# A change to a kernel

A Trainium2 kernel in Tile for eight cores. Each change is traced through the code before it is run; then its result is given, and at the end why.

## The inputs

From the reference program:

~~~python
D_MODEL = 2048
BATCH = 1
SEQ = 512
DEPTH = 1
ATT_HEADS = 8
ATT_HEAD_DIM = 128
ATT_WIDTH = ATT_HEADS * ATT_HEAD_DIM
DILATION_PATTERNS = ((128, 1), (512, 4), (2048, 16))
BLOCK = 128
MLSTM_HEADS = 4
MLSTM_HEAD_DIM = 256
MLSTM_WIDTH = MLSTM_HEADS * MLSTM_HEAD_DIM
MLSTM_CHUNK = 64
CONV_WIDTH = 4
NORM_EPS = 1e-6
IN_SPLITS = (ATT_WIDTH,) * 4 + (MLSTM_WIDTH,) * 5 + (2 * MLSTM_HEADS, D_MODEL, D_MODEL)
IN_COLS = sum(IN_SPLITS)
kernel_name = 'hybrid_dilated_attn_mlstm_block'
_drawn_inputs = setup_float32
def setup_float32(seed: int = 0) -> dict:
    key = jax.random.key(0)
    ks = jax.random.split(key, 16)
    nrm = jax.random.normal
    f32 = jnp.float32
    x = nrm(ks[0], (BATCH, SEQ, D_MODEL), f32)
    c = nrm(ks[1], (BATCH, D_MODEL), f32)
    norm_gain = 1.0 + 0.02 * nrm(ks[2], (DEPTH, D_MODEL), f32)
    w_ada = nrm(ks[3], (DEPTH, D_MODEL, 3 * D_MODEL), f32) * (0.5 * D_MODEL ** -0.5)
    b_ada = 0.02 * nrm(ks[4], (DEPTH, 3 * D_MODEL), f32)
    w_in = nrm(ks[5], (DEPTH, D_MODEL, IN_COLS), f32) * (D_MODEL ** -0.5)
    b_i = 0.1 * nrm(ks[6], (DEPTH, MLSTM_HEADS), f32)
    b_f = jnp.linspace(3.0, 6.0, MLSTM_HEADS, dtype=f32)[None] + 0.1 * nrm(ks[7], (DEPTH, MLSTM_HEADS), f32)
    b_gate_if = jnp.concatenate([b_i, b_f], axis=-1)
    conv_w = nrm(ks[8], (DEPTH, CONV_WIDTH, 2 * MLSTM_WIDTH), f32) * (CONV_WIDTH ** -0.5)
    conv_b = 0.02 * nrm(ks[9], (DEPTH, 2 * MLSTM_WIDTH), f32)
    mlstm_norm_gain = 1.0 + 0.02 * nrm(ks[10], (DEPTH, MLSTM_WIDTH), f32)
    w_proj_attn = nrm(ks[11], (DEPTH, ATT_WIDTH, D_MODEL), f32) * (ATT_WIDTH ** -0.5)
    w_proj_mlstm = nrm(ks[12], (DEPTH, MLSTM_WIDTH, D_MODEL), f32) * (MLSTM_WIDTH ** -0.5)
    w_out = nrm(ks[13], (DEPTH, D_MODEL, D_MODEL), f32) * (D_MODEL ** -0.5)
    final_gain = 1.0 + 0.02 * nrm(ks[14], (D_MODEL,), f32)
    return {'x': x, 'c': c, 'norm_gain': norm_gain, 'w_ada': w_ada, 'b_ada': b_ada, 'w_in': w_in,
            'b_gate_if': b_gate_if, 'conv_w': conv_w, 'conv_b': conv_b,
            'mlstm_norm_gain': mlstm_norm_gain, 'w_proj_attn': w_proj_attn,
            'w_proj_mlstm': w_proj_mlstm, 'w_out': w_out, 'final_gain': final_gain}
def setup_float32(seed=0):
    import zlib
    import numpy as np
    out = dict(_drawn_inputs(seed))
    spreads = {}
    factors = {'norm_gain': 8.0,
     'b_ada': 3.777,
     'conv_b': 200.0,
     'mlstm_norm_gain': 105.792,
     'final_gain': 19.955}
    for name, (base, spread) in spreads.items():
        noise = np.random.default_rng([zlib.crc32(name.encode()), seed]).standard_normal(out[name].shape)
        drawn = base * np.exp(spread * noise) if base else spread * noise
        out[name] = __import__('jax').numpy.asarray(drawn.astype(out[name].dtype))
    for name, factor in factors.items():
        out[name] = (out[name] * factor).astype(out[name].dtype)
    return out
def setup_inputs():
    return {k: jnp.asarray(v).astype(jnp.bfloat16) for k, v in setup_float32(0).items()}
~~~

## The kernel

This version passes the check below. Parts that the changes do not touch are left out, as marked.

~~~python
import numpy as np
import concourse.bass as bass
from concourse import mybir
from concourse.libnrt import ArmIdentity, PhysicalAddress, get_dma_mask_from_physical
BF = mybir.dt.bfloat16
F32 = mybir.dt.float32
ACT = mybir.ActivationFunctionType
ALU = mybir.AluOpType
AX = mybir.AxisListType
GROUPS = [list(range(8))]
# ... lines 11 to 17 stand in the diff
    ident_np = np.eye(128, dtype=np.float32)
    c_i = np.arange(512)[None, :]
    p_i = np.arange(128)[:, None]
    delta = 384 + p_i - c_i
    cnt = ((delta >= 0) & (delta <= 128)).astype(np.float32)
    cnt += ((delta >= 0) & (delta % 4 == 0)).astype(np.float32)
# ... lines 24 to 35 left out
    x, cvec, w_ada, w_in = ins["x"], ins["c"], ins["w_ada"], ins["w_in"]
    import contextlib
    st = contextlib.ExitStack()
    with st:
        cp = st.enter_context(tc.sbuf_pool(name="const", bufs=1))
        wp = st.enter_context(tc.sbuf_pool(name="wring", bufs=14))
        RS = [128, 16, 264]
        wk = st.enter_context(tc.sbuf_pool(name="work", bufs=2))
        ps = st.enter_context(tc.psum_pool(name="ps", bufs=5))
        pa = st.enter_context(tc.psum_pool(name="pa", bufs=3))
        big = []
        def load(out, in_, depth=3):
            d = nc.sync.dma_start(out=out, in_=in_)
            if len(big) >= depth:
                tc.add_manual_dep(
                    d.ins, big[-depth].ins.name,
                    mybir.DependencyInfo(mybir.DependencyClass.Sync, mybir.DependencyReason.DATA),
                    reason="queue depth")
            big.append(d)
            return d
        def small(out, in_):
            return nc.scalar.dma_start(out=out, in_=in_)
        ET = mybir.EngineType
        xr = wk.tile([128, 1024], BF, name="xr", tag="y", bufs=3)
# ... lines 60 to 66 stand in the diff
        for i in range(2):
# ... lines 68 to 97 stand in the diff
        nc.gpsimd.memset(crow[:], 0.0)
        bif = cp.tile([128, 8], BF, name="bif")
        identf = cp.tile([128, 128], F32, name="identf")
        slope = cp.tile([128, 2], F32, name="slope")
        tri = cp.tile([128, 128], BF, name="tri")
        lcnt_t = cp.tile([128, 512], F32, name="lcnt", tag="uall")
        smalls = [
            lambda: nc.sync.dma_start(out=crow[0:4, :].rearrange("k (q c) -> k q c", q=2),
                                      in_=ins["conv_w"][0].rearrange("k (q c) -> k q c", q=2)[:, :, bass.ds(pair * 256, 256)]),
            lambda: nc.sync.dma_start(out=crow[4:5, :].rearrange("k (q c) -> k q c", q=2),
                                      in_=ins["conv_b"].rearrange("k (q c) -> k q c", q=2)[:, :, bass.ds(pair * 256, 256)]),
            lambda: nc.sync.dma_start(out=crow[5:6, 0:256], in_=ins["mlstm_norm_gain"][:, bass.ds(pair * 256, 256)]),
            lambda: nc.sync.dma_start(out=slope[:], in_=c_slope[bass.ds(pair, 1), :, :].rearrange("a p c -> (a p) c")),
            lambda: nc.sync.dma_start(out=lcnt_t[:], in_=c_lcnt[:, :]),
            lambda: nc.sync.dma_start(out=bif[:], in_=ins["b_gate_if"][0:1, :].partition_broadcast(128)),
            lambda: nc.sync.dma_start(out=tri[:], in_=c_tri[:, :]),
            lambda: nc.sync.dma_start(out=identf[:], in_=c_identf[:, :]),
        ]
        def mid():
            if smalls:
                smalls.pop(0)()
        wv = w_in[0].rearrange("(kt p) c -> p kt c", p=128)
        offs = [pair * 256 + role * 4096,
# ... lines 121 to 131 stand in the diff
            return load(pieces[j][:, qq * 4:(qq + 1) * 4, 0:256], wv[:, qq * 4:(qq + 1) * 4, bass.ds(offs[j], 256)])
        def load_piece(j):
            t = wp.tile(RS, BF, name=f"win{j}", tag="w")
            if j == 2:
                nc.sync.dma_start(out=t[:, :, 256:264], in_=wv[:, :, 9216:9224])
            for hh in range(2):
# ... lines 138 to 161 stand in the diff
            for _ in range(n):
                nc.tensor.matmul(wps[:], lhsT=wz[:, 0:128], rhs=wz[:], start=True, stop=True)
        with tc.manual_schedule(engines={ET.PE, ET.Activation, ET.DVE, ET.Pool, ET.SP}):
            nc.vector.memset(wz[:], 0.0)
            nc.gpsimd.memset(neghalf[:], -0.5)
            with tc.collective(replica_groups=GROUPS, shared_outs=[*yall, modall[:]], sems=NQ + 1) as cc:
                def send_h(q):
                    return cc.remote_dma_broadcast_einops(
                        yall[q].rearrange("p r k t -> p r (k t)"),
                        yT[:, q * 4:(q + 1) * 4, :].rearrange("p k t -> p (k t)"),
                        remote_sem=cc.sems[q], repeat="R p f -> S p R f")
                nc.scalar.activation(out=y[:, 0:512], in_=xr[:, 0:512], func=ACT.Square, accum_out=ss[:, 0:1])
                nc.vector.scalar_tensor_tensor(out=y[:, 512:1024], in0=xr[:, 512:1024], scalar=1.0,
                                               in1=xr[:, 512:1024], op0=ALU.mult, op1=ALU.mult, accum_out=ss[:, 1:2])
                warm(4)
                ssq = pa.tile([128, 1], F32, name="ssq", tag="pa")
                for i in range(2):
                    nc.tensor.matmul(ssq[:], lhsT=pairs[:], rhs=ss[:, i:i + 1], start=(i == 0), stop=(i == 1))
                nc.scalar.activation(out=rstd[:], in_=ssq[:], func=ACT.Sqrt, scale=1.0 / 2048, bias=epsc[:])
                nc.vector.reciprocal(rstd[:], rstd[:])
                nc.scalar.activation(out=y[:, 512:1024], in_=xr[:, 512:1024], func=ACT.Copy, scale=rstd[:])
                nc.vector.tensor_scalar(out=y[:, 0:512], in0=xr[:, 0:512], scalar1=rstd[:], scalar2=None, op0=ALU.mult)
                def trans(src, dst):
                    for g in range(2):
                        tp = ps.tile([128, 4, 128], BF, name="tp", tag="mm")
                        for k in range(4):
                            j = g * 4 + k
# ... lines 189 to 197 stand in the diff
                        for k in range(2):
# ... lines 199 to 210 stand in the diff
                nc.vector.tensor_copy(pcol[:], pcol_ps[:])
                nc.vector.tensor_copy(modb[:], pcol[:, 16:64])
# ... lines 213 to 234 stand in the diff
                fps = []
                for i in range(4):
# ... lines 237 to 243 stand in the diff
                                                    scalar2=modS[:, k:k + 1], op0=ALU.mult, op1=ALU.add)
                        else:
                            nc.scalar.activation(out=hT[:, k, :].rearrange("p (r t) -> p r t", t=64), in_=yall[q][:, :, k % 4, :], func=ACT.Identity, scale=modA[:, k:k + 1],
                                                 bias=modS[:, k:k + 1])
                    for i in range(4):
                        for k in range(q * 4, q * 4 + 4):
                            nc.tensor.matmul(fps[i][:], lhsT=pieces[i // 2][:, k, (i % 2) * 128:(i % 2) * 128 + 128],
                                             rhs=hT[:, k, :], start=(k == 0), stop=(k == 15))
                first = []
                first_t = cp.tile([128, 4, 512], BF, name="first_t", tag="gall")
                for i in range(4):
                    t = first_t[:, i, :]
                    nc.scalar.copy(t, fps[i][:])
                    first.append(t)
            ccol_ps = pa.tile([128, 4, 6], BF, name="ccol_ps", tag="pa")
# ... lines 259 to 280 stand in the diff
                nc.tensor.matmul(p[:], lhsT=piece[:, k, c0:c0 + 128], rhs=hT[:, k, :], start=(k == 0), stop=(k == 15))
            return p
        def projN(piece, tt, n):
            p = ps.tile([128, n], F32, name="pn", tag="mm")
            for k in range(16):
# ... lines 286 to 293 stand in the diff
            for m in range(16):
                for k in range(2):
                    nc.tensor.matmul(mg_ps[:, m:m + 1], lhsT=wa[2][:, k, m * 128:(m + 1) * 128], rhs=ct[:, k:k + 1],
# ... lines 297 to 305 stand in the diff
            with tc.sbuf_pool(name="attn", bufs=1) as ap, tc.sbuf_pool(name="attn2", bufs=2) as ap2:
                delta_t = ap.tile([128, 512], F32, name="delta")
                nc.gpsimd.iota(delta_t[:], [[-1, 512]], base=384, channel_multiplier=1,
                               allow_small_or_imprecise_dtypes=True)
                bias = []
                for h in range(2):
                    b = ap.tile([128, 512], F32, name=f"bias{h}")
                    nc.vector.scalar_tensor_tensor(out=b[:], in0=delta_t[:], scalar=slope[:, h:h + 1], in1=lcnt_t[:],
                                                   op0=ALU.mult, op1=ALU.add)
                    bias.append(b)
                sz = []
                qT, kT = first[0:2], first[2:4]
                vt = ap.tile([128, 4, 256], BF, name="vt")
                for tt in range(4):
                    nc.scalar.copy(vt[:, tt, :], projN(pieces[2], tt, 256)[:])
                mg_gemv()
                PT = []
                for h in range(2):
                    pt = ap.tile([128, 4, 512], BF, name=f"PT{h}")
                    PT.append(pt)
                    for tt in range(4):
                        n = (tt + 1) * 128
                        sp = pa.tile([128, n], F32, name="sp", tag="pa")
# ... lines 329 to 331 left out
                        nc.vector.scalar_tensor_tensor(out=sm[:], in0=sp[:], scalar=128.0 ** -0.5,
                                                       in1=bias[h][:, 512 - n:512], op0=ALU.mult, op1=ALU.add)
                        nm = ap2.tile([128, 1], F32, name="nm", tag="nm")
                        nc.vector.tensor_reduce(out=nm[:], in_=sm[:], axis=AX.X, op=ALU.max, negate=True)
                        pr = ap2.tile([128, n], BF, name="pr", tag="pr")
                        den = ap2.tile([128, 1], F32, name="den", tag="den")
                        nc.scalar.activation(out=pr[:], in_=sm[:], func=ACT.Exp, bias=nm[:], accum_out=den[:])
                        rd = ap2.tile([128, 1], F32, name="rd", tag="rd")
                        nc.vector.reciprocal(rd[:], den[:])
                        pn = ap2.tile([128, n], BF, name="pn2", tag="pn2")
                        nc.vector.tensor_scalar(out=pn[:], in0=pr[:], scalar1=rd[:], scalar2=0.5,
                                                op0=ALU.mult, op1=ALU.mult)
                        tp = pa.tile([128, tt + 1, 128], BF, name="ptp", tag="pa")
                        for s in range(tt + 1):
                            nc.tensor.transpose(tp[:, s, :], pn[:, s * 128:(s + 1) * 128], identb[:])
                        nc.vector.tensor_copy(pt[:, 0:tt + 1, tt * 128:(tt + 1) * 128], tp[:])
                for h in range(2):
                    p = projT(pieces[3], h * 128)
                    th = ap.tile([128, 512], BF, name=f"th{h}")
                    nc.scalar.activation(out=th[:], in_=p[:], func=ACT.Tanh, scale=0.5)
                    s = ap.tile([128, 512], BF, name=f"sz{h}")
                    nc.vector.scalar_tensor_tensor(out=s[:], in0=th[:], scalar=1.0, in1=p[:], op0=ALU.add, op1=ALU.mult)
                    sz.append(s)
                for h in range(2):
                    op = pa.tile([128, 512], F32, name="op", tag="pa")
# ... lines 357 to 368 stand in the diff
                ones1 = mp.tile([1, 128], F32, name="ones1")
                nc.gpsimd.memset(ones1[:], 1.0)
                onesr = mp.tile([1, 512], F32, name="onesr")
                nc.gpsimd.memset(onesr[:], 1.0)
                va = mp.tile([128, 4, 257], BF, name="va")
                nc.gpsimd.memset(va[:, :, 256:257], 1.0)
                qk = []
                def conv(i):
                    p = first[i]
                    acc = mp2.tile([128, 512], F32, name="acc", tag="acc")
                    nc.scalar.activation(out=acc[:], in_=p[:], func=ACT.Identity, scale=ccol[:, i, 3:4], bias=ccol[:, i, 4:5])
                    for d in range(1, 4):
                        nc.vector.scalar_tensor_tensor(out=acc[:, d:], in0=p[:, 0:512 - d], scalar=ccol[:, i, 3 - d:4 - d],
                                                       in1=acc[:, d:], op0=ALU.mult, op1=ALU.add)
                    th = mp2.tile([128, 512], BF, name="cth", tag="cth")
                    nc.scalar.activation(out=th[:], in_=acc[:], func=ACT.Tanh, scale=0.5)
                    t = mp.tile([128, 512], BF, name=f"qk{i}")
                    nc.vector.scalar_tensor_tensor(out=t[:], in0=th[:], scalar=1.0, in1=acc[:], op0=ALU.add, op1=ALU.mult)
                    qk.append(t)
# ... lines 388 to 390 left out
                for tt in range(4):
                    p = projN(pieces[2], tt, 264)
                    nc.scalar.copy(va[:, tt, 0:256], p[:, 0:256])
                    nc.vector.tensor_tensor(out=ifs[:, tt, :], in0=p[:, 256:264], in1=bif[:], op=ALU.add)
                ig = mp.tile([128, 4], F32, name="ig")
                fg = mp.tile([128, 4], F32, name="fg")
                nc.vector.tensor_copy(ig[:].rearrange("p (a b) -> p a b", b=1), ifs[:, :, bass.ds(pair, 1)])
                nc.vector.tensor_copy(fg[:].rearrange("p (a b) -> p a b", b=1), ifs[:, :, bass.ds(pair + 4, 1)])
                ab = mp.tile([128, 4], F32, name="ab")
                nc.vector.scalar_tensor_tensor(out=ab[:], in0=fg[:], scalar=-1.0, in1=fg[:], op0=ALU.mult, op1=ALU.max)
# ... lines 401 to 462 left out
                for tt in range(4):
                    nump = pa.tile([128, 257], F32, name="nump", tag="pa")
# ... lines 465 to 467 left out
                    nc.scalar.activation(out=r2[:, tt:tt + 1], in_=nump[:, 256:257], func=ACT.Abs, scale=2.0)
                    nc.vector.scalar_tensor_tensor(out=g[:, tt, :], in0=to[:, tt, :], scalar=1.0, in1=nump[:, 0:256],
                                                   op0=ALU.add, op1=ALU.mult)
# ... lines 471 to 474 left out
                nc.vector.reciprocal(rv[:], rv[:])
                t1 = mp.tile([128, 4], F32, name="t1")
                nc.vector.tensor_tensor(out=t1[:].rearrange("p (a b) -> p a b", b=1), in0=mv[:, :, 1:2],
                                        in1=rv[:].rearrange("p (a b) -> p a b", b=1), op=ALU.mult)
                nc.vector.tensor_tensor(out=t1[:], in0=t1[:], in1=rv[:], op=ALU.mult)
                nc.vector.tensor_scalar(out=t1[:], in0=t1[:], scalar1=EPS, scalar2=None, op0=ALU.add)
                nc.gpsimd.tensor_tensor(out=t1[:], in0=t1[:], in1=neghalf[:], op=ALU.pow)
                nc.vector.tensor_tensor(out=t1[:], in0=t1[:], in1=rv[:], op=ALU.mult)
                hz = mp.tile([128, 4, 256], BF, name="hz")
                for tt in range(4):
                    p = projN(pieces[4], tt, 256)
                    th = mp2.tile([128, 256], BF, name="zth", tag="zth")
                    nc.scalar.activation(out=th[:], in_=p[:], func=ACT.Tanh, scale=0.5)
                    sz = mp2.tile([128, 256], BF, name="szm", tag="szm")
                    nc.vector.scalar_tensor_tensor(out=sz[:], in0=th[:], scalar=1.0, in1=p[:], op0=ALU.add, op1=ALU.mult)
                    hn = mp2.tile([128, 256], BF, name="hn", tag="hn")
                    nc.vector.tensor_scalar(out=hn[:], in0=g[:, tt, :], scalar1=mv[:, tt, 0:1], scalar2=t1[:, tt:tt + 1],
                                            op0=ALU.subtract, op1=ALU.mult)
                    nc.vector.tensor_tensor(out=hz[:, tt, :], in0=hn[:], in1=sz[:], op=ALU.mult)
                for c in range(2):
# ... lines 495 to 518 stand in the diff
        with tc.collective(replica_groups=GROUPS, shared_outs=[mgall[:]], sems=1) as cc:
# ... lines 520 to 618 stand in the diff
~~~

## The check

Each version is built for the chip and then run in the instruction-level simulator with its race detector on. The run must end, and the outputs must be finite and agree with the reference within bounds. A version can fail by a data race, a semaphore race, a deadlock, NaN or inf, wrong values, a read of memory that it has not written, or a refusal by the build. The simulator fills memory that was never written with NaN and refuses most reads of bytes that still belong to an earlier tile. Tile gives a tile its slot at its first write; tiles of one tag take their slots in the order in which the code first writes them, while other ready work may be reordered; a deadlock over slots is found when the kernel is built.

## Change 1, to the kernel above

~~~diff
--- before.py
+++ after.py
@@ -11,7 +11,9 @@
 EPS = 1e-6
 def input_shard_spec():
     every = ("core_a", "core_b", "hbm")
-    return {"x": (None, every, None), "c": (None, every), "w_ada": (None, every, None)}
+    return {"x": (None, ("core_a", "core_b"), None), "c": (None, every), "w_ada": (None, every, None),
+            "w_proj_attn": (None, None, "hbm"), "w_proj_mlstm": (None, None, "hbm"), "w_out": (None, None, "hbm"),
+            "final_gain": ("hbm",)}
 def kernel(tc, ins, outs):
     nc = tc.nc
     import ml_dtypes
@@ -60,7 +62,7 @@
         ct = cp.tile([128, 2], BF, name="ct")
         identb = cp.tile([128, 128], BF, name="identb")
         pairs = cp.tile([128, 128], F32, name="pairs")
-        prow = cp.tile([80, 128], BF, name="prow")
+        prow = cp.tile([72, 128], BF, name="prow")
         wa_view = w_ada[0].rearrange("(p k) c -> p k c", k=2)
         wa = []
         yall = []
@@ -68,30 +70,31 @@
             t = wp.tile(RS, BF, name=f"yall{i}", tag="w")
             v = t[:].rearrange("p a b -> p (a b)")[:, 0:4096].rearrange("p (q r k t) -> p q r k t", q=2, r=8, k=4)
             yall += [v[:, 0], v[:, 1]]
-        def load_wa(i, n):
-            t = wp.tile(RS, BF, name=f"wa{i}", tag="w")
-            v = t[:].rearrange("p a b -> p (a b)")[:, 0:4096].rearrange("p (k c) -> p k c", k=2)
-            for hh in range(n):
-                m = 2048 // n
-                load(v[:, :, hh * m:(hh + 1) * m], wa_view[:, :, i * 2048 + hh * m:i * 2048 + (hh + 1) * m], depth=4)
-            wa.append(v)
+        def load_wa(i, n, hh):
+            if hh == 0:
+                t = wp.tile(RS, BF, name=f"wa{i}", tag="w")
+                wa.append(t[:].rearrange("p a b -> p (a b)")[:, 0:4096].rearrange("p (k c) -> p k c", k=2))
+            m = 2048 // n
+            load(wa[i][:, :, hh * m:(hh + 1) * m], wa_view[:, :, i * 2048 + hh * m:i * 2048 + (hh + 1) * m], depth=4)
         epsc = cp.tile([128, 1], F32, name="epsc")
         junk = cp.tile([128, 1], F32, name="junk")
         with tc.manual_schedule(engines={ET.SP, ET.Activation, ET.DVE}):
             nc.vector.memset(epsc[:], EPS)
             nc.scalar.activation(out=junk[:], in_=epsc[:], func=ACT.Sqrt)
-            nc.sync.dma_start(out=xr[:], in_=x[0].rearrange("t (h f) -> (t h) f", h=2))
+            load_wa(0, 2, 0)
+            pid = nc.partition_id()
+            pair = nc.s_assert_within(pid >> 1, 0, 3)
+            role = nc.s_assert_within(pid & 1, 0, 1)
+            nc.sync.dma_start(out=xr[:], in_=x[0][bass.ds(role * 64, 64), :].rearrange("t (h f) -> (t h) f", h=2))
             nc.sync.dma_start(out=ct[:], in_=cvec[0].rearrange("(p k) -> p k", k=2))
             small(pairs[:], c_pairs[:, :])
             small(identb[:], c_identb[:, :])
-            load_wa(0, 2)
+            load_wa(0, 2, 1)
             nc.sync.dma_start(out=prow[0:16, :], in_=ins["norm_gain"][0].rearrange("(a b) -> a b", b=128))
             nc.sync.dma_start(out=prow[16:64, :], in_=ins["b_ada"][0].rearrange("(a b) -> a b", b=128))
-            nc.sync.dma_start(out=prow[64:80, :], in_=ins["final_gain"].rearrange("(a b) -> a b", b=128))
-            load_wa(1, 2)
-            pid = nc.partition_id()
-            pair = nc.s_assert_within(pid >> 1, 0, 3)
-            role = nc.s_assert_within(pid & 1, 0, 1)
+            nc.sync.dma_start(out=prow[64:72, :], in_=ins["final_gain"].rearrange("(a b) -> a b", b=128))
+            load_wa(1, 2, 0)
+            load_wa(1, 2, 1)
             sw_index = {e: role for e in (ET.PE, ET.Activation, ET.DVE, ET.Pool)}
             tc.switch_hint(sw_index, 2, label="role")
         crow = cp.tile([6, 512], BF, name="crow")
@@ -121,11 +124,10 @@
                 pair * 256 + 1024 + role * 4096,
                 pair * 256 + 2048 + role * 4096,
                 pair * 256 + 3072 + role * 4096,
-                (pair * 512 + 9224) * (1 - role) + (pair * 256 + 8192) * role,
-                (pair * 512 + 9480) * (1 - role) + (pair * 512 + 11528) * role,
-                pair * 512 + 11272]
-        offs[4] = pair * 512 + 9224 - role * (pair * 256 + 1032)
-        offs[5] = pair * 512 + 9480 + role * 2048
+                pair * 256 + 9224 - role * 1032,
+                pair * 256 + 10248,
+                pair * 256 + 11272,
+                pair * 256 + 12296]
         offs = [nc.s_assert_within(o, 0, 13320 - 256) for o in offs]
         pieces = [wp.tile(RS, BF, name=f"win{j}", tag="w") for j in range(2)]
         def load_q(j, qq):
@@ -138,24 +140,23 @@
                 load(t[:, hh * 8:(hh + 1) * 8, 0:256], wv[:, hh * 8:(hh + 1) * 8, bass.ds(offs[j], 256)])
                 mid()
             pieces.append(t)
-        with tc.manual_schedule(engines={ET.SP}):
-            load_q(0, 0)
         hT = cp.tile([128, 16, 512], BF, name="hT", tag="hT")
         NQ = 4
         ss = cp.tile([128, 2], F32, name="ss")
         rstd = cp.tile([128, 1], F32, name="rstd")
         neghalf = cp.tile([128, 4], F32, name="neghalf")
-        pcol = cp.tile([128, 80], F32, name="pcol")
+        pcol = cp.tile([128, 72], F32, name="pcol")
         modsh = cp.tile([128, 32], F32, name="modsh")
         modall = cp.tile([128, 8, 32], F32, name="modall")
         mods = cp.tile([128, 32], F32, name="mods")
         modb = cp.tile([128, 48], F32, name="modb")
         modS = mods[:, 0:16]
         modA = mods[:, 16:32]
-        xTm = cp.tile([128, 16, 64], BF, name="xTm")
+        xTm = cp.tile([128, 8, 128], BF, name="xTm")
         y = wk.tile([128, 1024], BF, name="yrow", tag="y", bufs=3)
+        xh = wk.tile([128, 1024], BF, name="xh", tag="y", bufs=3)
         yT = wk.tile([128, 16, 64], BF, name="yT", tag="y", bufs=3)
-        wz = cp.tile([128, 512], BF, name="wz")
+        wz = cp.tile([128, 512], BF, name="wz", tag="gall")
         ccol = cp.tile([128, 4, 6], F32, name="ccol")
         def warm(n):
             wps = ps.tile([128, 512], F32, name="warm_ps", tag="mm")
@@ -189,9 +190,15 @@
                             nc.tensor.transpose(tp[:, k, :], src[:, j * 128:(j + 1) * 128], identb[:])
                         v = tp[:].rearrange("p k (t h) -> p h k t", h=2)
                         nc.vector.tensor_copy(dst[:, g * 4:g * 4 + 4, :], v[:, 0])
-                        nc.scalar.copy(dst[:, 8 + g * 4:12 + g * 4, :], v[:, 1])
-                trans(y, yT)
+                        last = nc.scalar.copy(dst[:, 8 + g * 4:12 + g * 4, :], v[:, 1])
+                    return last
+                last = trans(y, yT)
+                def after(d, ins_):
+                    tc.add_manual_dep(d.ins, ins_.ins.name,
+                                      mybir.DependencyInfo(mybir.DependencyClass.Sync, mybir.DependencyReason.DATA),
+                                      reason="the broadcast goes first")
                 incs = [send_h(0)]
+                after(load_q(0, 0), last)
                 mod_ps = pa.tile([128, 32], F32, name="mod_ps", tag="pa")
                 def gemv(m0, m1):
                     for m in range(m0, m1):
@@ -199,12 +206,11 @@
                             nc.tensor.matmul(mod_ps[:, m:m + 1], lhsT=wa[m // 16][:, k, (m % 16) * 128:(m % 16 + 1) * 128],
                                              rhs=ct[:, k:k + 1], start=(k == 0), stop=(k == 1))
                 gemv(0, 8)
-                trans(xr, xTm)
                 warm(4)
                 gemv(8, 16)
                 warm(4)
-                pcol_ps = pa.tile([128, 80], BF, name="pcol_ps", tag="pa")
-                nc.tensor.transpose(pcol_ps[:], prow[:], identb[0:80, 0:80])
+                pcol_ps = pa.tile([128, 72], BF, name="pcol_ps", tag="pa")
+                nc.tensor.transpose(pcol_ps[:], prow[:], identb[0:72, 0:72])
                 gemv(16, 24)
                 warm(4)
                 gemv(24, 32)
@@ -213,22 +219,22 @@
                 nc.vector.tensor_scalar(out=modb[:, 16:32], in0=modb[:, 16:32], scalar1=1.0, scalar2=None, op0=ALU.add)
                 modc = nc.vector.tensor_copy(modsh[:], mod_ps[:])
                 minc = cc.remote_dma_broadcast_einops(modall[:], modsh[:], remote_sem=cc.sems[NQ], repeat="R p f -> S p R f")
-                for q in range(1, NQ):
-                    incs.append(send_h(q))
-                d = load_q(1, 0)
-                tc.add_manual_dep(d.ins, modc.ins.name,
-                                  mybir.DependencyInfo(mybir.DependencyClass.Sync, mybir.DependencyReason.DATA),
-                                  reason="the broadcast goes first")
+                after(load_q(1, 0), modc)
                 for qq in range(1, 4):
                     for j in range(2):
                         load_q(j, qq)
                         mid()
                 load_piece(2)
-                load_wa(2, 2)
-                for j in range(3, 7):
+                load(xh[:], x[0][:, bass.ds(role * 1024, 1024)])
+                load_wa(2, 2, 0)
+                load_wa(2, 2, 1)
+                for j in range(3, 8):
                     load_piece(j)
                 warm(8)
                 cc.wait_inc(cc.sems[NQ], minc, acquire=[modall[:]])
+                cc.wait_inc(cc.sems[0], incs[0], acquire=[yall[0]])
+                for q in range(1, NQ):
+                    incs.append(send_h(q))
                 nc.vector.tensor_reduce(out=mods[:], in_=modall[:].rearrange("p r c -> p c r"), axis=AX.X, op=ALU.add)
                 nc.vector.tensor_tensor(out=mods[:], in0=mods[:], in1=modb[:, 0:32], op=ALU.add)
                 nc.vector.tensor_tensor(out=modA, in0=modA, in1=pcol[:, 0:16], op=ALU.mult)
@@ -237,7 +243,8 @@
                     fp = ps.tile([128, 512], F32, name="pj", tag="mm")
                     fps.append(fp)
                 for q in range(NQ):
-                    cc.wait_inc(cc.sems[q], incs[q], acquire=[yall[q]])
+                    if q:
+                        cc.wait_inc(cc.sems[q], incs[q], acquire=[yall[q]])
                     for k in range(q * 4, q * 4 + 4):
                         if k % 4 != 3:
                             nc.vector.tensor_scalar(out=hT[:, k, :].rearrange("p (r t) -> p r t", t=64), in0=yall[q][:, :, k % 4, :], scalar1=modA[:, k:k + 1],
@@ -259,22 +266,26 @@
             for i in range(4):
                 nc.tensor.transpose(ccol_ps[:, i, :], crow[:, i * 128:(i + 1) * 128], identb[0:6, 0:6])
             nc.vector.tensor_copy(ccol[:], ccol_ps[:])
+            for g in range(2):
+                tp = ps.tile([128, 4, 128], BF, name="xtp", tag="mm")
+                for k in range(4):
+                    nc.tensor.transpose(tp[:, k, :], xh[:, (g * 4 + k) * 128:(g * 4 + k + 1) * 128], identb[:])
+                nc.vector.tensor_copy(xTm[:, g * 4:g * 4 + 4, :], tp[:])
         wpa = ins["w_proj_attn"][0].rearrange("(kt p) c -> p kt c", p=128)
         wpm = ins["w_proj_mlstm"][0].rearrange("(kt p) c -> p kt c", p=128)
         wo = ins["w_out"][0].rearrange("(kt p) c -> p kt c", p=128)
         wproj, wout = [], []
-        for j in range(8):
+        for j in range(4):
             t = wp.tile(RS, BF, name=f"wpr{j}", tag="w")
             load(t[:, 0:8, 0:256], wpa[:, :, j * 256:(j + 1) * 256])
             load(t[:, 8:16, 0:256], wpm[:, :, j * 256:(j + 1) * 256])
             wproj.append(t)
-        def load_wout(j, pool, tag):
-            t = pool.tile(RS, BF, name=f"wou{j}", tag=tag)
+        for j in range(4):
+            t = wp.tile(RS, BF, name=f"wou{j}", tag="w")
             for hh in range(2):
-                load(t[:, hh * 8:(hh + 1) * 8, 0:256], wo[:, hh * 8:(hh + 1) * 8, j * 256:(j + 1) * 256])
+                load(t[:, hh * 8:(hh + 1) * 8, 0:256],
+                     wo[:, bass.ds(role * 8 if hh == 0 else 8 - role * 8, 8), j * 256:(j + 1) * 256])
             wout.append(t)
-        for j in range(6):
-            load_wout(j, wp, "w")
         def projT(piece, c0):
             p = ps.tile([128, 512], F32, name="pj", tag="mm")
             for k in range(16):
@@ -286,8 +297,8 @@
                 nc.tensor.matmul(p[:], lhsT=hT[:, k, tt * 128:(tt + 1) * 128], rhs=piece[:, k, 0:n],
                                  start=(k == 0), stop=(k == 15))
             return p
-        u = cp.tile([128, 8, 2, 64], BF, name="u")
-        gsh = cp.tile([128, 8, 6, 64], BF, name="gsh")
+        u = cp.tile([128, 4, 2, 2, 128], BF, name="u")
+        gsh = cp.tile([128, 4, 2, 3, 128], BF, name="gsh")
         mgsh = cp.tile([128, 16], F32, name="mgsh")
         def mg_gemv():
             mg_ps = pa.tile([128, 16], F32, name="mg_ps", tag="pa")
@@ -297,9 +308,9 @@
                                      start=(k == 0), stop=(k == 1))
             nc.vector.tensor_copy(mgsh[:], mg_ps[:])
         def gate_tiles(lst):
-            for slot, (pc, c0) in enumerate(lst):
+            for half, slot, pc, c0 in lst:
                 p = projT(pieces[pc], c0)
-                nc.scalar.activation(out=gsh[:, :, slot, :], in_=p[:].rearrange("p (s t) -> p s t", t=64),
+                nc.scalar.activation(out=gsh[:, :, half, slot, :], in_=p[:].rearrange("p (g t) -> p g t", t=128),
                                      func=ACT.Tanh, scale=0.5)
         for arm_role in tc.Switch(sw_index, 2, hint="role"):
           if arm_role == 0:
@@ -357,12 +368,13 @@
                     for s in range(4):
                         nc.tensor.matmul(op[:, s * 128:512], lhsT=vt[:, s, h * 128:(h + 1) * 128],
                                          rhs=PT[h][:, s, s * 128:512], start=(s == 0), stop=(s == 3))
-                    nc.vector.tensor_tensor(out=u[:, :, h, :], in0=op[:].rearrange("p (s t) -> p s t", t=64),
-                                            in1=sz[h][:].rearrange("p (s t) -> p s t", t=64), op=ALU.mult)
-                gate_tiles([(4, 0), (4, 128), (5, 0), (5, 128), (6, 0), (6, 128)])
+                    nc.vector.tensor_tensor(out=u[:, :, 0, h, :], in0=op[:].rearrange("p (g t) -> p g t", t=128),
+                                            in1=sz[h][:].rearrange("p (g t) -> p g t", t=128), op=ALU.mult)
+                    nc.vector.tensor_copy(u[:, :, 1, h, :], u[:, :, 0, h, :])
+                gate_tiles([(0, 0, 4, 0), (0, 1, 4, 128), (1, 0, 5, 0), (1, 1, 5, 128), (0, 2, 6, 0), (1, 2, 7, 0)])
           else:
             with tc.sbuf_pool(name="ml", bufs=1) as mp, tc.sbuf_pool(name="ml2", bufs=2) as mp2:
-                nc.gpsimd.memset(gsh[:, :, 2:6, :], 0.0)
+                nc.gpsimd.memset(gsh[:, :, :, 1:3, :], 0.0)
                 hg = mp.tile([128, 2], F32, name="hg")
                 nc.vector.tensor_scalar(out=hg[:].rearrange("p (a b) -> p a b", b=1), in0=ccol[:, 0:2, 5:6], scalar1=0.5,
                                         scalar2=None, op0=ALU.mult)
@@ -495,24 +507,23 @@
                     tp = pa.tile([128, 512], BF, name="utp", tag="pa")
                     for tt in range(4):
                         nc.tensor.transpose(tp[:, tt * 128:(tt + 1) * 128], hz[:, tt, c * 128:(c + 1) * 128], identb[:])
-                    nc.vector.tensor_scalar(out=u[:, :, c, :], in0=tp[:].rearrange("p (s t) -> p s t", t=64),
+                    nc.vector.tensor_scalar(out=u[:, :, 0, c, :], in0=tp[:].rearrange("p (g t) -> p g t", t=128),
                                             scalar1=hg[:, c:c + 1], scalar2=None, op0=ALU.mult)
-                gate_tiles([(5, 0), (5, 128)])
+                    nc.vector.tensor_copy(u[:, :, 1, c, :], u[:, :, 0, c, :])
+                gate_tiles([(0, 0, 6, 128), (1, 0, 7, 128)])
         lp = st.enter_context(tc.sbuf_pool(name="latep", bufs=1))
-        for j in range(6, 8):
-            load_wout(j, lp, f"w{j}")
-        uall = cp.tile([128, 8, 2, 64], BF, name="uall", tag="uall")
+        uall = cp.tile([128, 8, 2, 128], BF, name="uall", tag="uall")
         with tc.collective(replica_groups=GROUPS, shared_outs=[uall[:]], sems=1) as cc:
             (r,) = cc.sems
             inc = cc.remote_dma_broadcast_einops(uall[:].rearrange("p r c t -> p r (c t)"),
-                                                 u[:].rearrange("p s c t -> p s (c t)"),
+                                                 u[:].rearrange("p g h c t -> p (g h) (c t)"),
                                                  remote_sem=r, rearrange="R p S f -> S p R f")
             cc.wait_inc(r, inc, acquire=[uall[:]])
-        gall = cp.tile([128, 8, 6, 64], BF, name="gall", tag="gall")
+        gall = cp.tile([128, 8, 3, 128], BF, name="gall", tag="gall")
         with tc.collective(replica_groups=GROUPS, shared_outs=[gall[:]], sems=1) as cc:
             (r,) = cc.sems
             inc = cc.remote_dma_broadcast_einops(gall[:].rearrange("p r c t -> p r (c t)"),
-                                                 gsh[:].rearrange("p s c t -> p s (c t)"),
+                                                 gsh[:].rearrange("p g h c t -> p (g h) (c t)"),
                                                  remote_sem=r, rearrange="R p S f -> S p R f")
             cc.wait_inc(r, inc, acquire=[gall[:]])
         mgall = cp.tile([128, 8, 16], F32, name="mgall")
@@ -520,99 +531,117 @@
             (r,) = cc.sems
             inc = cc.remote_dma_broadcast_einops(mgall[:], mgsh[:], remote_sem=r, repeat="R p f -> S p R f")
             cc.wait_inc(r, inc, acquire=[mgall[:]])
-        gcol = cp.tile([128, 16], F32, name="gcol")
-        nc.vector.tensor_reduce(out=gcol[:], in_=mgall[:].rearrange("p r c -> p c r"), axis=AX.X, op=ALU.add)
-        nc.vector.tensor_tensor(out=gcol[:], in0=gcol[:], in1=pcol[:, 48:64], op=ALU.add)
+        gcol = cp.tile([128, 8], F32, name="gcol")
+        nc.vector.tensor_reduce(out=gcol[:], in_=mgall[:, :, bass.ds(role * 8, 8)].rearrange("p r c -> p c r"),
+                                axis=AX.X, op=ALU.add)
+        nc.vector.tensor_tensor(out=gcol[:], in0=gcol[:], in1=modb[:, bass.ds(role * 8 + 32, 8)], op=ALU.add)
         nc.vector.tensor_scalar(out=gcol[:], in0=gcol[:], scalar1=0.5, scalar2=None, op0=ALU.mult)
-        late = lp.tile([128, 4, 1024], BF, name="late")
-        mT = late[:, 0, :].rearrange("p (a b) -> p a b", b=64)
-        for q in range(4):
-            ya = ps.tile([128, 4, 64], F32, name="ya", tag="mm")
-            yb = ps.tile([128, 4, 64], F32, name="yb", tag="mm")
-            for which, yp in ((0, ya), (1, yb)):
-                for d in range(4):
-                    dt = q * 4 + d
-                    w = wproj[dt // 2]
-                    c0 = (dt % 2) * 128
-                    for k in range(8):
-                        nc.tensor.matmul(yp[:, d, :], lhsT=w[:, which * 8 + k, c0:c0 + 128],
-                                         rhs=uall[:, 2 * (k // 2) + which, k % 2, :], start=(k == 0), stop=(k == 7))
-            gf = gall[:].rearrange("p r c t -> p (r c t)")
-            mm = wk.tile([128, 2, 256], F32, name="mm3", tag="y", bufs=3)
-            nc.vector.scalar_tensor_tensor(out=mm[:, 0, :], in0=gf[:, q * 768:q * 768 + 256], scalar=1.0,
-                                           in1=ya[:].rearrange("p a b -> p (a b)"), op0=ALU.add, op1=ALU.mult)
-            nc.vector.scalar_tensor_tensor(out=mm[:, 1, :], in0=gf[:, q * 768 + 256:q * 768 + 512], scalar=1.0,
-                                           in1=yb[:].rearrange("p a b -> p (a b)"), op0=ALU.add, op1=ALU.mult)
-            m1 = mm[:, 0, :].rearrange("p (a b) -> p a b", b=64)
-            m2 = mm[:, 1, :].rearrange("p (a b) -> p a b", b=64)
-            nc.vector.tensor_tensor(out=mT[:, q * 4:(q + 1) * 4, :], in0=m1, in1=m2, op=ALU.add)
-        onec = cp.tile([128, 1], BF, name="onec")
-        nc.vector.memset(onec[:], 1.0)
-        ssp = pa.tile([128, 1], F32, name="ssp", tag="pa")
-        wf = late[:, 1, :].rearrange("p (a b) -> p a b", b=64)
-        sq = late[:, 2, :].rearrange("p (a b) -> p a b", b=64)
-        nc.scalar.activation(out=junk[:], in_=gcol[:, 0:1], func=ACT.Sqrt, scale=0.0, bias=epsc[:])
-        for c0, n in ((0, 4), (4, 4), (8, 4), (12, 3), (15, 1)):
-            op = ps.tile([128, n, 64], F32, name="opj", tag="mm")
-            for d in range(n):
-                dt = c0 + d
-                w = wout[dt // 2]
-                cc0 = (dt % 2) * 128
-                for k in range(16):
-                    nc.tensor.matmul(op[:, d, :], lhsT=w[:, k, cc0:cc0 + 128], rhs=mT[:, k, :], start=(k == 0), stop=(k == 15))
-            rr = wk.tile([128, n, 64], F32, name="rr", tag="y", bufs=3)
-            for d in range(n):
-                nc.vector.scalar_tensor_tensor(out=rr[:, d, :], in0=op[:, d, :], scalar=gcol[:, c0 + d:c0 + d + 1],
-                                               in1=xTm[:, c0 + d, :], op0=ALU.mult, op1=ALU.add)
-            nc.scalar.activation(out=sq[:, c0:c0 + n, :], in_=rr[:], func=ACT.Square)
-            if c0 < 12:
-                for d in range(n):
-                    nc.scalar.activation(out=wf[:, c0 + d, :], in_=rr[:, d, :], func=ACT.Copy,
-                                         scale=pcol[:, 64 + c0 + d:65 + c0 + d])
-            else:
-                nc.vector.tensor_tensor(out=wf[:, c0:c0 + n, :], in0=rr[:],
-                                        in1=pcol[:, 64 + c0:64 + c0 + n].unsqueeze(2).to_broadcast([128, n, 64]),
-                                        op=ALU.mult)
-        for half in range(2):
-            for dt in range(16):
-                nc.tensor.matmul(ssp[half * 64:(half + 1) * 64, :], lhsT=sq[:, dt, :], rhs=onec[:], start=(dt == 0), stop=(dt == 15))
-        rs = cp.tile([128, 1], F32, name="rs")
-        nc.scalar.activation(out=rs[:], in_=ssp[:], func=ACT.Sqrt, scale=1.0 / 2048, bias=epsc[:])
-        nc.vector.reciprocal(rs[:], rs[:])
-        fin = late[:, 3, :]
-        for g in range(2):
-            tp = ps.tile([128, 4, 128], BF, name="ftp", tag="mm")
-            for half in range(2):
-                for k in range(4):
-                    dt = half * 8 + g * 4 + k
-                    nc.tensor.transpose(tp[half * 64:(half + 1) * 64, k, :], wf[:, dt, :], identb[:])
-            if g == 0:
-                nc.vector.tensor_scalar(out=fin[:, 0:512], in0=tp[:].rearrange("p a b -> p (a b)"), scalar1=rs[:], scalar2=None, op0=ALU.mult)
-            else:
-                nc.scalar.activation(out=fin[:, 512:1024], in_=tp[:].rearrange("p a b -> p (a b)"), func=ACT.Copy, scale=rs[:])
-        every = cp.tile([128, 8, 1024], BF, name="every", tag="hT")
         phys_of = {}
         for k in range(256):
             a = ArmIdentity(k, n=256)
             phys_of[(a.node_id_4, a.logical)] = k % 128
-        with tc.collective(replica_groups=GROUPS, shared_outs=[every[:]], sems=1) as cc:
+        def bits(m):
+            return bin(m).count("1")
+        mT = lp.tile([128, 2, 4, 128], BF, name="mT")
+        pT = lp.tile([128, 2, 4, 128], BF, name="pT")
+        gf = gall[:].rearrange("p r c t -> p (r c t)").rearrange("p (a f) -> p a f", f=768)
+        with tc.collective(replica_groups=GROUPS, shared_outs=[pT[:]], sems=2) as cc:
+            for q in range(2):
+                ya = ps.tile([128, 4, 128], F32, name="ya", tag="mm")
+                yb = ps.tile([128, 4, 128], F32, name="yb", tag="mm")
+                for which, yp in ((0, ya), (1, yb)):
+                    for d in range(4):
+                        dt = q * 4 + d
+                        w = wproj[dt // 2]
+                        c0 = (dt % 2) * 128
+                        for k in range(8):
+                            nc.tensor.matmul(yp[:, d, :], lhsT=w[:, which * 8 + k, c0:c0 + 128],
+                                             rhs=uall[:, 2 * (k // 2) + which, k % 2, :], start=(k == 0), stop=(k == 7))
+                mm = lp.tile([128, 2, 512], F32, name=f"mm{q}")
+                for which, yp in ((0, ya), (1, yb)):
+                    nc.vector.scalar_tensor_tensor(out=mm[:, which, :].rearrange("p (a f) -> p a f", a=2),
+                                                   in0=gf[:, 2 * q:2 * q + 2, which * 256:which * 256 + 256], scalar=1.0,
+                                                   in1=yp[:].rearrange("p (a b) t -> p a (b t)", a=2),
+                                                   op0=ALU.add, op1=ALU.mult)
+                nc.vector.tensor_tensor(out=mT[:, q].rearrange("p k t -> p (k t)"), in0=mm[:, 0, :], in1=mm[:, 1, :], op=ALU.add)
+                for arm in tc.SwitchCoreId([ET.Pool], n=256):
+                    rank = arm.logical % 8
+                    other = phys_of[(arm.node_id_4, arm.logical - rank + (rank ^ 1))]
+                    dst = PhysicalAddress.from_phys(other, node_id=arm.node_id_4)
+                    cc.remote_dma(pT[:, q].rearrange("p k t -> p (k t)"), mT[:, q].rearrange("p k t -> p (k t)"),
+                                  remote_sem=cc.sems[q], pid=dst.pnc, routing_id=dst.rid,
+                                  dma_engine_mask=get_dma_mask_from_physical(arm.pa.phys, other))
+                    cc.wait_inc(cc.sems[q], bits(get_dma_mask_from_physical(other, arm.pa.phys)), acquire=[pT[:, q]])
+        onec = cp.tile([128, 1], BF, name="onec")
+        nc.vector.memset(onec[:], 1.0)
+        nc.scalar.activation(out=junk[:], in_=gcol[:, 0:1], func=ACT.Sqrt, scale=0.0, bias=epsc[:])
+        ssp = pa.tile([128, 1], F32, name="ssp", tag="pa")
+        sq = lp.tile([128, 8, 128], BF, name="sq")
+        wf = lp.tile([128, 8, 128], BF, name="wf")
+        fin = lp.tile([128, 1026], BF, name="fin")
+        every = lp.tile([128, 8, 1026], BF, name="every")
+        ops = [ps.tile([128, 4, 128], F32, name=f"opj{i}", tag="mm") for i in range(2)]
+        def wout_mm(dts, ks):
+            for dt in dts:
+                for k in ks:
+                    src = mT if k < 8 else pT
+                    nc.tensor.matmul(ops[dt // 4][:, dt % 4, :], lhsT=wout[dt // 2][:, k, (dt % 2) * 128:(dt % 2) * 128 + 128],
+                                     rhs=src[:, (k % 8) // 4, k % 4, :], start=(k == 0 and dt % 4 == 0),
+                                     stop=(k == 15 and dt % 4 == 3))
+        wout_mm(range(8), range(0, 4))
+        wout_mm(range(4), range(8, 12))
+        wout_mm(range(4, 8), range(8, 12))
+        with tc.collective(replica_groups=GROUPS, shared_outs=[every[:]], sems=1, alternate_barrier_sems=True) as cc:
             (r,) = cc.sems
-            for arm in tc.SwitchCoreId([ET.Pool], n=256):
-                rank = arm.logical % 8
-                base = arm.logical - rank
-                root = phys_of[(arm.node_id_4, base)]
-                if rank == 0:
-                    cc.wait_entry_barrier(synchronizes=[every[:]])
-                    total = sum(bin(get_dma_mask_from_physical(phys_of[(arm.node_id_4, base + j)], root)).count("1")
-                                for j in range(1, 8))
-                    cc.wait_inc(r, total, acquire=[every[:]])
-                else:
-                    dst = PhysicalAddress.from_phys(root, node_id=arm.node_id_4)
-                    cc.remote_dma(every[:, rank, :], fin, remote_sem=r, pid=dst.pnc, routing_id=dst.rid,
-                                  dma_engine_mask=get_dma_mask_from_physical(arm.pa.phys, root))
-        ov = outs[0][0].rearrange("(r t) (h f) -> h t r f", t=64, h=2)
-        nc.sync.dma_start(out=ov[0][:, 0, :], in_=fin[0:64, :])
-        nc.scalar.dma_start(out=ov[1][:, 0, :], in_=fin[64:128, :])
+            for q in range(2):
+                wout_mm(range(q * 4, q * 4 + 4), range(4, 8))
+                wout_mm(range(q * 4, q * 4 + 4), range(12, 16))
+                rr = lp.tile([128, 4, 128], F32, name=f"rr{q}")
+                for d in range(4):
+                    dt = q * 4 + d
+                    nc.vector.scalar_tensor_tensor(out=rr[:, d, :], in0=ops[q][:, d, :], scalar=gcol[:, dt:dt + 1],
+                                                   in1=xTm[:, dt, :], op0=ALU.mult, op1=ALU.add)
+                nc.scalar.activation(out=sq[:, q * 4:q * 4 + 4, :], in_=rr[:], func=ACT.Square)
+                nc.vector.tensor_tensor(out=wf[:, q * 4:q * 4 + 4, :], in0=rr[:],
+                                        in1=pcol[:, 64 + q * 4:68 + q * 4].unsqueeze(2).to_broadcast([128, 4, 128]), op=ALU.mult)
+                for dt in range(q * 4, q * 4 + 4):
+                    nc.tensor.matmul(ssp[:], lhsT=sq[:, dt, :], rhs=onec[:], start=(dt == 0), stop=(dt == 7))
+                tp = ps.tile([128, 4, 128], BF, name="ftp", tag="mm")
+                for k in range(4):
+                    nc.tensor.transpose(tp[:, k, :], wf[:, q * 4 + k, :], identb[:])
+                nc.scalar.copy(fin[:, q * 512:(q + 1) * 512], tp[:].rearrange("p a b -> p (a b)"))
+                if q:
+                    nc.vector.tensor_copy(fin[:, 1024:1026].bitcast(F32), ssp[:])
+                lo, hi = q * 512, (q * 514 + 512)
+                for arm in tc.SwitchCoreId([ET.Pool], n=256):
+                    rank = arm.logical % 8
+                    base = arm.logical - rank
+                    root = phys_of[(arm.node_id_4, base)]
+                    if rank == 0:
+                        if q == 0:
+                            cc.wait_entry_barrier(synchronizes=[every[:]])
+                        else:
+                            total = 2 * sum(bits(get_dma_mask_from_physical(phys_of[(arm.node_id_4, base + j)], root))
+                                            for j in range(1, 8))
+                            cc.wait_inc(r, total, acquire=[every[:]])
+                    else:
+                        dst = PhysicalAddress.from_phys(root, node_id=arm.node_id_4)
+                        cc.remote_dma(every[:, rank, lo:hi], fin[:, lo:hi], remote_sem=r, pid=dst.pnc, routing_id=dst.rid,
+                                      dma_engine_mask=get_dma_mask_from_physical(arm.pa.phys, root))
+        ov = outs[0][0].rearrange("(g t) (h f) -> g t h f", t=128, h=2)
+        rs = cp.tile([128, 4], F32, name="rs")
         with tc.If(pid == 0):
-            nc.sync.dma_start(out=ov[0][:, 1:8, :], in_=every[0:64, 1:8, :])
-            nc.scalar.dma_start(out=ov[1][:, 1:8, :], in_=every[64:128, 1:8, :])
+            nc.vector.tensor_copy(every[:, 0, 1024:1026], fin[:, 1024:1026])
+            nc.vector.tensor_reduce(out=rs[:], in_=every[:, :, 1024:1026].bitcast(F32).rearrange("p (g h) o -> p g (h o)", h=2),
+                                    axis=AX.X, op=ALU.add)
+            nc.scalar.activation(out=rs[:], in_=rs[:], func=ACT.Sqrt, scale=1.0 / 2048, bias=epsc[:])
+            nc.vector.reciprocal(rs[:], rs[:])
+            for g in range(4):
+                for h in range(2):
+                    src = fin[:, 0:1024] if g + h == 0 else every[:, 2 * g + h, 0:1024]
+                    dst = every[:, 2 * g + h, 0:1024]
+                    if g and h:
+                        nc.scalar.activation(out=dst, in_=src, func=ACT.Copy, scale=rs[:, g:g + 1])
+                    else:
+                        nc.vector.tensor_scalar(out=dst, in0=src, scalar1=rs[:, g:g + 1], scalar2=None, op0=ALU.mult)
+                nc.sync.dma_start(out=ov[g], in_=every[:, 2 * g:2 * g + 2, 0:1024])
~~~

### Trace

1. The diff, in order.
 - Specs: `x` is split over core_a and core_b only; `w_proj_*`, `w_out` and `final_gain` are split over hbm.
 - `prow`/`pcol`: 80 to 72 rows.
 - `load_wa` issues by half; `xr` comes from `bass.ds(role * 64, 64)`.
 - `offs` gets eight entries; `load_q(0, 0)` moves behind `send_h(0)`.
 - `xTm` is [128,8,128], fed by the new `xh` (tag "y"); `wz` takes tag "gall".
 - Sends 1 to 3 move behind two waits.
 - `wpr` and `wou` are four tiles each.
 - `u`, `gsh`, `uall` and `gall` are reshaped.
 - The tail is new: pair exchange `mT`/`pT`, `ops` accumulation, `every` gather with partial sums, final scaling inside `tc.If(pid == 0)`.

2. Input indices. 512 tokens over four pairs give 128 local rows; rows role*64 to +64 are token block pid*64. `(64, 2*1024)` rearranges to 128 partitions, so the norm code sees the old shape. `final_gain` has 1024 local values, 8 rows of 128, in `prow[64:72]`. `offs[7]` at pair 3 is 12296+768 = 13064 = 13320−256, inside the assert. `offs[4]` for role 1 is 9224−1032 = 8192, the mLSTM z columns. These agree.

3. Ring "y", three slots. First writes run `xr`, `y`, `yT`, `xh`. Could `xh` land on live `xr`? With `trans(xr, xTm)` gone, the last readers of `xr` build `y`, long before the load on SP. For its slot `xh` then waits for those readers only. The later `mm3` and `rr` users have moved to `lp`. No cycle.

4. Ring "w", 14 slots. Two `yall`, three `wa` and eight `win` make 13; eight more follow, so seven slots are reused. `wa0`, `wa1`, both `yall` tiles, `win0` and `win1` are free before the Switch; the last waits for a reader in an arm. The old code had 12 plus 14, which waited on more arm readers. SP is not among the Switch engines.

5. Tag "gall". `wz`, `first_t` and `gall` share one slot. All printed `warm` calls precede the first copy to `first_t`, which therefore waits for PE's last read of `wz`. Both arms read `first_t` before `gall` is a collective output.

6. Waits in the first collective. Every core issues `send_h(0)` and the modulation broadcast before it waits on `cc.sems[NQ]` and `cc.sems[0]`. Only then come sends 1 to 3, followed by waits 1 to 3. No core's first two sends depend on another core's later ones. `load_q(0, 0)` waits for the ACT copy, whose inputs were queued earlier. No cycle.

7. Gates. Destination (g,h) receives tokens g, half h. Role 0 fills slots 0, 1, 2 with gate-1 tile 0, gate-1 tile 1 and gate-2 tile 0; role 1 fills slot 0 with gate-2 tile 1 and slots 1 and 2 with zero. Per pair, 768 columns read g1, g1, g2, g2, 0, 0. For q=1, pairs 2 and 3 are feature tiles 4 to 7. `which*256` selects the right gate. Both halves of `u` are written, the second copied from the first.

8. Pair exchange. Core rank r writes `pT[:, q]` on r^1, on `cc.sems[q]`; the wait counts the bits of the mask from other to self, the sender's own mask. Within this collective each semaphore serves one DMA, so no other send of it can meet the wait. `wout` slots 0 to 7 hold k-tiles role*8 onward, matching `mT`; slots 8 to 15 hold the other half, matching `pT`. For k=10: `src[:, 0, 2]`, correct.

9. `ops` accumulation. Each tile is 4*128*4 = 2048 bytes, one bank. `start` is set only at dt%4==0, k=0. Does dt=1, k=0 without start add stale data? The Trainium skill's PSUM page says a first matmul clears the bits of the whole bank on its quadrants, and a later one overwrites where the bit is clear. M is 128, so all quadrants are covered. Dt 0 precedes dt 1 in a bank on one PE queue, whose matmuls complete in program order. The last one for q=0 is dt 3, k=15, with stop. `ssp` stays open over both q in a bank of its own; the transposes go elsewhere. PSUM tag "mm": `ya`,`yb` twice and `opj0` fill five, `opj1` takes `ya`'s slot after DVE reads it, and `ftp` takes `yb`'s.

10. SBUF bytes, because `lp` grew. `wp` 14*8448 = 118272; `wk` 6144; `cp` with 32-byte padding about 44512 (hT 16384, gall 6144, gsh 6144, u 4096, uall 4096, xTm 2048, the rest 5600). `lp`: mT, pT, sq, wf 8192; mm 8192; rr 4096; fin 2080; every 16416; together 38976. Sum 207904, below about 208 KiB. It fits; the arm pools, partly unprinted, are closed before `lp` opens. Those pools see about 3 KiB more beneath them, an unformable total.

11. The gather. Senders move columns 0:512, then 512:1026, on `r`; root waits for twice the mask sum, reached only when all 14 DMAs have landed. `fin[:, 0:512]` is under transmission while 512:1026 is written: disjoint. Columns 1024:1026 start at byte 2048, and row pitch 2052 is divisible by 4, so the F32 bitcast is aligned. A fast pair could leave the exchange before others, so its next barrier signal might mix with the earlier barrier; `alternate_barrier_sems=True` separates the two.

12. Final block. `every[:, 0, 1024:1026]` is written from `fin` before the reduce; ranks 1 to 7 come from remote writes acquired by the wait. Columns 0:1024 of rank 0 are written from `fin`. Could the bf16 copy of an F32 word disturb it? The low half may look like a bf16 NaN; if altered, only low mantissa bits change, under 2^-7 relative, and the sum stays finite. Whether such a pattern counts as a NaN on the way is not shown by any printed line. The reduce gives [128,4], token block g; `ov[g]` takes (h f) from ranks 2g, 2g+1. Correct layout.

13. Gains. `gcol` takes eight columns at role*8 from `mgall` and from `modb` 32+role*8; `modb` 32:48 equals the former `pcol` 48:64. `xTm` is the same feature half.

14. Weighing. No certain fault emerged. The riskiest access is unstarted accumulation into `ops`, closed by the whole-bank clear at dt%4==0, k=0; next is `every`, closed by `total = 2 * sum(...)`. Residual doubts are the split-word copy and arm-pool space. A pass is expected.

Verdict before the run: it passes the check (chance of passing: 75 in 100).

### Result

The version produced NaN or inf.

~~~text
concourse.bass_interp.WorkerFailure: Worker process crashed during simulation: 2 (exit code 1), 4 (exit code 1), 5 (exit code 1), 6 (exit code 1), 8 (exit code 1)
Worker 2 raised bass_rust.NonfiniteError: fin_2670 has 2 nan elements, 0.0030398832684824903%
(The other workers' errors are in this exception's `raised`, and on stderr.)
~~~

## Trying a fix

Worker 2's line says that a read of `fin` held 2 NaN elements, 0.0030398832684824903%; the other workers' errors are not printed. Two over that share is 65792 = 128*514, the second send's `fin[:, 512:1026]` counted in bf16. The change writes `ssp` through `fin[:, 1024:1026].bitcast(F32)`, and `remote_dma` reads the word as two bf16 values. A low half with exponent bits all ones and a nonzero mantissa is a NaN there, though the sum is finite. Step 12 raised this for the root's copy only, which is the same slip. The repair must carry the sum as finite bf16 values: its rounded value in column 1024 and the remainder in 1025. This mends the send and the root's copy, and leaves the transfers' shapes alone; the reader then adds both columns.

~~~diff
--- before.py
+++ after.py
@@ -612,5 +612,6 @@
                 nc.scalar.copy(fin[:, q * 512:(q + 1) * 512], tp[:].rearrange("p a b -> p (a b)"))
                 if q:
-                    nc.vector.tensor_copy(fin[:, 1024:1026].bitcast(F32), ssp[:])
+                    nc.vector.tensor_copy(fin[:, 1024:1025], ssp[:])
+                    nc.vector.tensor_tensor(out=fin[:, 1025:1026], in0=ssp[:], in1=fin[:, 1024:1025], op=ALU.subtract)
                 lo, hi = q * 512, (q * 514 + 512)
                 for arm in tc.SwitchCoreId([ET.Pool], n=256):
@@ -631,7 +632,10 @@
         ov = outs[0][0].rearrange("(g t) (h f) -> g t h f", t=128, h=2)
         rs = cp.tile([128, 4], F32, name="rs")
+        rsum = cp.tile([128, 8], F32, name="rsum")
         with tc.If(pid == 0):
             nc.vector.tensor_copy(every[:, 0, 1024:1026], fin[:, 1024:1026])
-            nc.vector.tensor_reduce(out=rs[:], in_=every[:, :, 1024:1026].bitcast(F32).rearrange("p (g h) o -> p g (h o)", h=2),
+            nc.vector.tensor_tensor(out=rsum[:].rearrange("p (a b) -> p a b", b=1), in0=every[:, :, 1024:1025],
+                                    in1=every[:, :, 1025:1026], op=ALU.add)
+            nc.vector.tensor_reduce(out=rs[:], in_=rsum[:].rearrange("p (g h) -> p g h", h=2),
                                     axis=AX.X, op=ALU.add)
             nc.scalar.activation(out=rs[:], in_=rs[:], func=ACT.Sqrt, scale=1.0 / 2048, bias=epsc[:])
~~~

Every bf16 value sent or copied is now a finite number. Value plus remainder keeps the sum to about 2^-16, well inside bf16 output error. The new tile `rsum` adds 32 bytes to 207904, below about 208 KiB. Transfer sizes, semaphores and increments stay as they were. The remaining risk is a second fault in the final block or the gather, which the NaN stopped from being reached. Chance of passing: 86 in 100.

The patched version passed the check.

The run confirms that the finite pair removes the NaN fault and meets the bounds; the patched version was not run on a chip. It cures the fault, with no added order between cores, but gives up the exact FP32 sum for two rounded BF parts. Worker 2's line gives only a name, a count and a share; that it reports a read is inferred from the size, which is that of the second send. "The repair must carry the sum as finite bf16 values" is too strong: an FP32 view of the whole transfer also makes those elements finite. No other printed place needs mending.

## Why change 1 failed

The rule, no NaN or inf in what an instruction reads under its own dtype, is inferred from the message and the check. About 1 lower half in 256 has all exponent bits set, and nearly all of those are NaN, so 128 sums give about 0.5 hits per core.

Before the change, `ssp` never left its core: `rs` was computed from it there in FP32, and `fin` held BF results only.

The Trainium skill describes a plain DMA as a memory copy of bytes. By that description the transfer would carry the sums unchanged on a chip; no chip run is shown, and what stopped this version is the checker. Had core 0's BF copy altered a lower half, the sum would move by less than 2^-7 relative.

The trace in hindsight. Step 12 came close, with "not shown by any printed line", and step 14 kept the doubt but still expected a pass. The stated check lists "NaN or inf" as a failure beside its demand that the outputs be finite, so a NaN pattern in a typed read had to be weighed as a failure and its chance counted: about four hits are expected over the eight cores, so at least one was very likely.

Step 11 passed the earlier read, `fin[:, lo:hi]` in the `remote_dma`, after testing only the count, alignment and disjoint columns.

Step 6 treats `cc.wait_inc` as holding the core before sends 1 to 3. By default it executes nothing and orders later accesses of the acquired buffers; the finding of no cycle survives. Step 11's account of what `alternate_barrier_sems=True` does rests on no printed line.

To carry over. When a change packs FP32 words into a BF tile through `bitcast`, list every later instruction that reads those columns under BF, transfers included, and estimate how often a lower half forms a NaN or inf pattern.
